# A change to a kernel

A Trainium2 kernel in Tile for eight cores. Each change is traced through the code before it is run; then its result is given, and at the end why.

## The inputs

From the reference program:

~~~python
D_MODEL = 1024
BATCH = 1
SEQ = 2048
DEPTH = 1
ATT_HEADS = 8
KV_HEADS = 2
GQA_GROUP = ATT_HEADS // KV_HEADS
HEAD_DIM = 64
ATT_WIDTH = ATT_HEADS * HEAD_DIM
KV_WIDTH = KV_HEADS * HEAD_DIM
WINDOW = 128
BLOCK = 128
SSM_WIDTH = D_MODEL - ATT_WIDTH
SSM_GROUP = 16
SSM_GROUPS = SSM_WIDTH // SSM_GROUP
SSM_STATE = 64
DT_MIN = 1e-3
DT_MAX = 1e-1
MIX_WIDTH = ATT_WIDTH + SSM_WIDTH
IN_WIDTH = ATT_WIDTH + 2 * KV_WIDTH + SSM_WIDTH
D_FF = 4 * D_MODEL
EPS = 1e-6
kernel_name = "hymba_style_swa_s5_hybrid_encoder"
_drawn_inputs = setup_float32
def setup_float32(seed: int = 0) -> dict:
    key = jax.random.key(0)
    ks = jax.random.split(key, 20)
    nrm = jax.random.normal
    f32 = jnp.float32
    x = nrm(ks[0], (BATCH, SEQ, D_MODEL), f32)
    norm1 = 1.0 + 0.05 * nrm(ks[1], (DEPTH, D_MODEL), f32)
    w_in = nrm(ks[2], (DEPTH, D_MODEL, IN_WIDTH), f32) * D_MODEL ** -0.5
    q_gain = 1.0 + 0.05 * nrm(ks[3], (DEPTH, HEAD_DIM), f32)
    k_gain = 1.0 + 0.05 * nrm(ks[4], (DEPTH, HEAD_DIM), f32)
    sink = 0.5 * nrm(ks[5], (DEPTH, ATT_HEADS), f32)
    lam_re = -0.5 + 0.01 * nrm(ks[6], (DEPTH, 2, SSM_GROUPS, SSM_STATE), f32)
    lam_im = (math.pi * jnp.arange(SSM_STATE, dtype=f32)
              + 0.01 * nrm(ks[7], (DEPTH, 2, SSM_GROUPS, SSM_STATE), f32))
    log_dt = jax.random.uniform(ks[8], (DEPTH, 2, SSM_GROUPS), f32,
                                minval=math.log(DT_MIN), maxval=math.log(DT_MAX))
    b_re = nrm(ks[9], (DEPTH, SSM_GROUPS, SSM_STATE, SSM_GROUP), f32) * (2 * SSM_GROUP) ** -0.5
    b_im = nrm(ks[10], (DEPTH, SSM_GROUPS, SSM_STATE, SSM_GROUP), f32) * (2 * SSM_GROUP) ** -0.5
    c_re = nrm(ks[11], (DEPTH, 2, SSM_GROUPS, SSM_GROUP, SSM_STATE), f32) * SSM_STATE ** -0.5
    c_im = nrm(ks[12], (DEPTH, 2, SSM_GROUPS, SSM_GROUP, SSM_STATE), f32) * SSM_STATE ** -0.5
    d_skip = nrm(ks[13], (DEPTH, SSM_WIDTH), f32)
    w_glu = nrm(ks[14], (DEPTH, SSM_WIDTH, 2 * SSM_WIDTH), f32) * SSM_WIDTH ** -0.5
    w_out = nrm(ks[15], (DEPTH, MIX_WIDTH, D_MODEL), f32) * (0.5 * MIX_WIDTH ** -0.5)
    norm2 = 1.0 + 0.05 * nrm(ks[16], (DEPTH, D_MODEL), f32)
    w_ff1 = nrm(ks[17], (DEPTH, D_MODEL, D_FF), f32) * D_MODEL ** -0.5
    w_ff2 = nrm(ks[18], (DEPTH, D_FF, D_MODEL), f32) * (0.5 * D_FF ** -0.5)
    return {"x": x, "norm1": norm1, "w_in": w_in, "q_gain": q_gain, "k_gain": k_gain,
            "sink": sink, "lam_re": lam_re, "lam_im": lam_im, "log_dt": log_dt,
            "b_re": b_re, "b_im": b_im, "c_re": c_re, "c_im": c_im, "d_skip": d_skip,
            "w_glu": w_glu, "w_out": w_out, "norm2": norm2, "w_ff1": w_ff1, "w_ff2": w_ff2}
def setup_float32(seed=0):
    import zlib
    import numpy as np
    out = dict(_drawn_inputs(seed))
    spreads = {}
    factors = {'norm1': 5.585,
     'q_gain': 8.0,
     'k_gain': 8.0,
     'sink': 8.0,
     'lam_re': 64.0,
     'lam_im': 17.989,
     'log_dt': 143.032,
     'b_re': 34.415,
     'b_im': 38.237,
     'c_re': 36.526,
     'c_im': 35.187,
     'norm2': 3.889}
    for name, (base, spread) in spreads.items():
        noise = np.random.default_rng([zlib.crc32(name.encode()), seed]).standard_normal(out[name].shape)
        drawn = base * np.exp(spread * noise) if base else spread * noise
        out[name] = __import__('jax').numpy.asarray(drawn.astype(out[name].dtype))
    for name, factor in factors.items():
        out[name] = (out[name] * factor).astype(out[name].dtype)
    return out
def setup_inputs():
    return {k: jnp.asarray(v).astype(jnp.bfloat16) for k, v in setup_float32(0).items()}
~~~

## The kernel

This version passes the check below. Parts that the changes do not touch are left out, as marked.

~~~python
import math
import numpy as np
import ml_dtypes
import concourse.bass as bass
from concourse import mybir
from concourse.replica_groups import get_cc_xor_peer_info
BF = mybir.dt.bfloat16
HF = mybir.dt.float16
F32 = mybir.dt.float32
ALU = mybir.AluOpType
ACTF = mybir.ActivationFunctionType
POOL = mybir.EngineType.Pool
SPE = mybir.EngineType.SP
GROUPS = [list(range(8))]
CORES = ("core_a", "core_b", "hbm")
EPS = 1e-6
MAGIC = 12582912.0
INV2PI = 1 / (2 * math.pi)
C1 = 6.28125
C2 = 2 * math.pi - C1
TRIG = "trig_and_small"
ETAB = "exp_and_others"
GC = math.sqrt(2 / math.pi)
NLE = "natural_log_exp_and_others"
NK = 36
def input_shard_spec():
    return {
        "x": (None, CORES, None),
        "lam_re": (None, None, CORES, None),
        "lam_im": (None, None, CORES, None),
        "log_dt": (None, None, CORES),
        "b_re": (None, CORES, None, None),
        "b_im": (None, CORES, None, None),
        "c_re": (None, None, CORES, None, None),
        "c_im": (None, None, CORES, None, None),
        "d_skip": (None, CORES),
    }
# ... lines 38 to 43 left out
    ident = np.eye(128, dtype=np.float32)
# ... lines 45 to 64 left out
def kernel(tc, ins, outs):
# ... lines 66 to 68 left out
    NCF = cf_np.shape[1]
# ... lines 70 to 74 left out
    kd_d = nc.dram_tensor("kd_scratch", [4, 16, 496], BF)
    gate_d = nc.dram_tensor("gate_scratch", [2, 16], BF)
    x = ins["x"]
    w1_d = ins["w_ff1"]
    w2_d = ins["w_ff2"]
    V, S, T, P, SP = nc.vector, nc.scalar, nc.tensor, nc.gpsimd, nc.sync
    def tt(o, a, b, op, eng=V):
        eng.tensor_tensor(o, a, b, op)
    with (
        tc.sbuf_pool(name="keep", bufs=1) as K_,
        tc.psum_pool(name="ps", bufs=1) as psp,
    ):
        def bank(name, shape, dt=F32):
            return psp.tile(shape, dt, name=name, tag="bank", bufs=3)
        def hold(name, shape, n, dt=F32):
            return psp.tile(shape, dt, name=name, tag=f"hold{n}", bufs=1)
        act = S.activation
        table = S.preload_act_table_set
        cb = K_.tile([128, 640], BF, name="cb")
        ident = cb[:, 0:128]
        bones = cb[:, 128:256]
        ndist = cb[:, 256:640]
        epst = K_.tile([128, 1], F32, name="epst")
        hpi = K_.tile([128, 1], F32, name="hpi")
        zz = K_.tile([128, 512], BF, name="zz")
        xo = K_.tile([128, 2, 1024], BF, name="xo")
        xmid = K_.tile([128, 2, 1024], F32, name="xmid")
        h2T = K_.tile([128, 8, 256], BF, name="h2T")
        g2c = K_.tile([128, 8], BF, name="g2c")
        g2f = K_.tile([128, 8], F32, name="g2f")
        ms2 = K_.tile([128, 4], F32, name="ms2")
        rs2 = K_.tile([128, 2], F32, name="rs2")
        with (
            tc.sbuf_pool(name="early", bufs=1) as E,
            tc.sbuf_pool(name="mid", bufs=1) as D_,
            tc.manual_schedule(),
            nc.allow_non_contiguous_dma("small parameter loads"),
        ):
            wiu = E.tile([128, 8, 512], BF, name="wiu")
            wikv = E.tile([128, 8, 256], BF, name="wikv")
            wiq = E.tile([128, 8, 4, 128], BF, name="wiq")
            hT = E.tile([128, 8, 256], HF, name="hT")
            identh = D_.tile([128, 128], HF, name="identh")
            wg = D_.tile([128, 4, 1024], BF, name="wg")
            wo = D_.tile([128, 8, 1024], BF, name="wo")
            edge = D_.tile([128, 2], F32, name="edge")
            qkg = E.tile([128, 2], BF, name="qkg")
            snk = D_.tile([128, 8], BF, name="snk")
            hf = D_.tile([128, 20], F32, name="hf")
            g1c = E.tile([128, 8], BF, name="g1c")
            r16 = E.tile([128, 4], F32, name="r16")
            tabh = E.tile([128, 2, 4, 128], HF, name="tabh")
            gg = E.tile([128, 2, 4, 17, 16], BF, name="gg")
            eT = E.tile([128, 16, 128], BF, name="eT")
            M = E.tile([128, 4, 272], BF, name="M")
            kvn = D_.tile([128, 4, 256], HF, name="kvn")
            ms = E.tile([128, 2], F32, name="ms")
            rs = E.tile([128, 2], F32, name="rs")
            g1f = E.tile([128, 8], F32, name="g1f")
            qn = D_.tile([128, 4, 256], HF, name="qn")
            U = E.tile([128, 8, 128], BF, name="U")
            X = E.tile([128, 2, 4, 130], BF, name="X")
            with tc.sbuf_pool(name="setup", bufs=1) as U_:
                cnt = [0]
                def small(shape, dt=F32):
                    cnt[0] += 1
                    return U_.tile(shape, dt, name=f"sm{cnt[0]}")
                stk = U_.tile([128, 2, 2, 64], BF, name="stk")
                lam = U_.tile([128, 2, 4], BF, name="lam")
                bri = U_.tile([128, 2, 2, 16], BF, name="bri")
                ldt = U_.tile([128, 2, 2, 2], BF, name="ldt")
                dsk = U_.tile([128, 4], BF, name="dsk")
                dskE = U_.tile([128, 4, 16], BF, name="dskE")
                bb = U_.tile([128, 176], BF, name="bb")
                bb4 = bb[:, 0:128].rearrange("p (r d h) -> p r d h", r=2, d=4)
                cf = U_.tile([128, NCF], BF, name="cf")
# ... lines 151 to 155 left out
                V.memset(bb[:, 128:176], 0.0)
                wi_v = ins["w_in"][0].rearrange("(kt p) n -> p kt n", p=128)
                for t in range(2):
                    SP.dma_start(out=xo[:, t, :], in_=x[0, t * 128:(t + 1) * 128, :])
                SP.dma_start(out=ldt[:].rearrange("p D P g -> p (D P g)"),
                             in_=ins["log_dt"][0].rearrange("D g -> (D g)").unsqueeze(0).to_broadcast([128, 8]))
                for ri, nm in ((0, "re"), (1, "im")):
                    SP.dma_start(out=lam[:, ri], in_=ins["lam_" + nm][0].rearrange("D (P g) p -> (g p) (D P)", g=2))
                SP.dma_start(out=cf[:], in_=cf_d[0:1, :].to_broadcast([128, NCF]))
                SP.dma_start(out=identh[:], in_=idh_d[:, :])
                P.dma_start(out=g1c[:], in_=ins["norm1"][0].rearrange("(k p) -> p k", p=128))
                for ri, nm in ((0, "re"), (1, "im")):
                    P.dma_start(out=stk[:, ri], in_=ins["c_" + nm][0].rearrange("D m h p -> (D m h) p").unsqueeze(1).to_broadcast([128, 2, 64]))
                for ri, nm in ((0, "re"), (1, "im")):
                    P.dma_start(out=bri[:, ri], in_=ins["b_" + nm][0].rearrange("(P g) p h -> (g p) P h", g=2))
                for kh in range(2):
                    SP.dma_start(out=wiu[:, kh * 4:kh * 4 + 4, :], in_=wi_v[:, kh * 4:kh * 4 + 4, 768:1280])
                SP.dma_start(out=cb[:], in_=cb_d[:, :])
                pid = P.partition_id()
                P.dma_start(out=edge[:], in_=edge_d[bass.ds(pid, 1)].rearrange("a p e -> (a p) e"))
                SP.dma_start(out=wikv[:], in_=wi_v[:, :, 512:768])
                SP.dma_start(out=hf[:], in_=hf_d[:, :])
                for h in range(2):
                    SP.dma_start(out=qkg[h * 64:(h + 1) * 64, 0:1], in_=ins["q_gain"][0].unsqueeze(1))
                    SP.dma_start(out=qkg[h * 64:(h + 1) * 64, 1:2], in_=ins["k_gain"][0].unsqueeze(1))
                for i in range(2):
                    for v in range(2):
                        SP.dma_start(out=wiq[:, :, i, v * 64:(v + 1) * 64], in_=wi_v[:, :, (v * 4 + i) * 64:(v * 4 + i + 1) * 64])
                SP.dma_start(out=snk[:], in_=ins["sink"][0:1, :].to_broadcast([128, 8]))
                for a in range(2):
                    SP.dma_start(out=dsk[a * 64:a * 64 + 16], in_=ins["d_skip"][0].rearrange("(g h) -> h g", g=4))
                SP.dma_start(out=g2c[:], in_=ins["norm2"][0].rearrange("(k p) -> p k", p=128))
                psz = hold("warm", [128, 512], 0)
                for _ in range(11):
                    T.matmul(psz[:], zz[:, 0:128], zz[:], start=True, stop=True)
                us = E.tile([128, 2, 512], BF, name="us")
                uc = E.tile([128, 2, 8, 64], BF, name="uc")
                dE = D_.tile([128, 2, 384], BF, name="dE")
                cm1 = tc.collective(replica_groups=GROUPS, shared_outs=[uc[:]], sems=1)
                cc1 = cm1.__enter__()
                P.memset(X[:, :, :, 0:1], 0.0)
                P.memset(X[:, :, :, 129:130], 0.0)
                P.memset(kvn[:, 0], 0.0)
                P.memset(kvn[:, 3], 0.0)
                junk = [E.tile([128, 1024], BF, name=f"junk{t}") for t in range(2)]
                h = [E.tile([128, 1024], HF, name=f"h{t}") for t in range(2)]
                act(junk[0][:], xo[:, 0, :], ACTF.Square, scale=1 / 32.0, accum_out=ms[:, 0:1])
                V.tensor_tensor_reduce(junk[1][:], xo[:, 1, :], xo[:, 1, :], 1.0 / 1024.0, 0.0, ALU.mult, ALU.add, ms[:, 1:2])
                dt_t = small([128, 2, 2, 2])
                def rsqrt_of(o, i):
                    act(o, i, ACTF.Ln, bias=epst[:])
                    act(o, o, ACTF.Exp, scale=-0.5)
                def scaled_rows(t):
                    V.tensor_scalar(h[t][:], xo[:, t, :], rs[:, t:t + 1], None, ALU.mult)
                pst = [None, None]
                def row_transposes(t):
                    pst[t] = bank("tp", [128, 8, 128], HF)
                    for k in range(8):
                        T.transpose(pst[t][:, k, :], h[t][:, k * 128:(k + 1) * 128], identh[:])
                def hT_out(t):
                    tok = slice(t * 128, (t + 1) * 128)
                    tt(hT[:, 0:5, tok], pst[t][:, 0:5], g1f[:, 0:5].unsqueeze(2).to_broadcast([128, 5, 128]), ALU.mult)
                    for k in range(5, 8):
                        act(hT[:, k, tok], pst[t][:, k], ACTF.Copy, scale=g1f[:, k:k + 1])
                lr, li = lam[:, 0], lam[:, 1]
                aw = small([128, 2, 4])
                a_t, w_t = aw[:, 0], aw[:, 1]
                cfk = cf[:, 0:4 * NK].rearrange("p (d k) -> p d k", d=4)
                cfn = cf[:, 4 * NK:].rearrange("p (D n) -> p D n", D=2).unsqueeze(2).to_broadcast([128, 2, 2, 128])
                ea = U_.tile([128, 4, NK], F32, name="ea")
                kq, wr, phi, phi16, tmp4 = (small([128, 4]) for _ in range(5))
                ang, rnd, aba = (U_.tile([128, 4, NK], F32, name=n_) for n_ in ("ang", "rnd", "aba"))
                angn, rndn = (U_.tile([128, 4, 128], F32, name=n_) for n_ in ("angn", "rndn"))
                ax, am1, s2, den = (small([128, 4]) for _ in range(4))
                ab, lsq, p1, p2, z = (small([128, 2, 4]) for _ in range(5))
                TWO_PI = 2 * math.pi * (1 - 1e-6)
                sc = U_.tile([128, 2, 4, NK], F32, name="sc")
                cc_ = U_.tile([128, 2, 4, 16], BF, name="cc_")
                cn = U_.tile([128, 4, 16], BF, name="cn")
                pwE = U_.tile([128, 2, 4, 16], BF, name="pwE")
                pwG = U_.tile([128, 2, 4, 17], BF, name="pwG")
                pwEx = U_.tile([128, 2, 4, 16, 16], BF, name="pwEx")
                pwGx = U_.tile([128, 2, 4, 17, 16], BF, name="pwGx")
                pa, pb = (U_.tile([128, 2, 4, 16], F32, name=f"pab{i}") for i in range(2))
                ee = U_.tile([128, 2, 4, 16, 16], BF, name="ee")
                ug = E.tile([128, 2, 4, 8, 16], BF, name="ug")
# ... lines 242 to 262 left out
                def horner(k):
                    V.scalar_tensor_tensor(am1[:], am1[:], 1 / math.factorial(k), ax[:], ALU.add, ALU.mult)
                def doubling():
                    V.scalar_tensor_tensor(am1[:], am1[:], 2.0, am1[:], ALU.add, ALU.mult)
# ... lines 267 to 293 left out
                def u_proj(t):
                    ps = psu[t] = hold("u", [128, 512], 1 + t)
                    for k in range(8):
                        T.matmul(ps[:], hT[:, k, t::2], wiu[:, k, :], start=(k == 0), stop=(k == 7))
# ... lines 298 to 303 left out
                def u_send(t):
                    return cc1.remote_dma_broadcast_einops(
                        uc[:, t], us[:, t, :], remote_sem=cc1.sems[0],
                        rearrange="R (c s) (S j) -> S (R c) s j", sizes=dict(s=8, j=64))
                n_u = u_send(0)
                P.tensor_scalar(rndn[:], angn[:], MAGIC, MAGIC, ALU.add, ALU.subtract)
                def powers(o, a, b):
                    tt(o[:], sc[:, :, :, a:b], ea[:, :, a:b].unsqueeze(1).to_broadcast([128, 2, 4, b - a]), ALU.mult)
                def spread(o, i, ri):
                    K = i.shape[3]
                    S.copy(o[:, ri].rearrange("p d s h -> p (d s) h"),
                           i[:, ri].rearrange("p d s -> p (d s)").unsqueeze(2).to_broadcast([128, 4 * K, 16]))
# ... lines 316 to 335 left out
                tt(bb4[:, 0], pa[:, 0], pb[:, 1], ALU.subtract)
                tt(bb4[:, 1], pa[:, 1], pb[:, 0], ALU.add)
                spread(pwEx, pwE, 1)
                S.copy(us[:, 1, :], psu[1][:])
                n_u += u_send(1)
                tt(angn[:], angn[:], rndn[:], ALU.subtract, P)
# ... lines 342 to 346 left out
                for g2 in range(2):
                    r = slice(g2 * 64, g2 * 64 + 64)
                    S.copy(cc_[r], psc[r].rearrange("p r (d g h) -> p r d g h", g=2, h=16)[:, :, :, g2])
                act(tabh[:, 0], angn[:], ACTF.Sin, scale=TWO_PI)
                act(rndn[:], angn[:], ACTF.Abs)
                act(tabh[:, 1], rndn[:], ACTF.Sin, scale=-TWO_PI, bias=hpi[:])
                SP.dma_start(out=gate_d[0:1, :], in_=uc[0:1, 0, 0, 0:16])
                for i in range(2, 4):
                    for v in range(2):
                        SP.dma_start(out=wiq[:, :, i, v * 64:(v + 1) * 64], in_=wi_v[:, :, (v * 4 + i) * 64:(v * 4 + i + 1) * 64])
                SP.dma_start(out=wg[:], in_=ins["w_glu"][0].rearrange("(m p) n -> p m n", p=128))
                SP.dma_start(out=wo[:, 4:8, :], in_=ins["w_out"][0, 512:1024, :].rearrange("(k p) n -> p k n", p=128))
                def product(eng, pw, xx, K, nm):
                    sh = [128, 4, K, 16]
                    t = U_.tile(sh, BF, name=nm, tag=nm, bufs=2)
                    eng.tensor_tensor(t[:], pw, xx.unsqueeze(2).to_broadcast(sh), ALU.mult)
                    return t
                pse = [None, None]
                def e_mul(ri):
                    t1 = product(V, pwEx[:, 1], bb4[:, ri], 16, "oEa")
                    t2 = product(V, pwEx[:, 0], bb4[:, 1 - ri], 16, "oEb")
                    tt(ee[:, ri], t1[:], t2[:], ALU.subtract if ri == 0 else ALU.add)
                def e_transposes(ri):
                    ps = pse[ri] = bank("eTp", [128, 8, 128], BF)
                    for j in range(8):
                        dp, t = j // 2, j % 2
                        T.transpose(ps[:, j, :], ee[:, ri, dp, t * 8:(t + 1) * 8, :].rearrange("p s h -> p (s h)"), ident)
                def e_out(ri):
                    S.copy(eT[:, ri * 8:(ri + 1) * 8, :], pse[ri][:])
                psq = [None, None]
                def q_proj(i):
                    ih, i2 = i // 2, i % 2
                    if i2 == 0:
                        psq[ih] = hold("qp", [128, 2, 256], ih)
                    for k in range(8):
                        T.matmul(psq[ih][:, i2, :], wiq[:, k, i, :], hT[:, k, :], start=(k == 0), stop=(k == 7))
                psk = hold("kp", [128, 256], 3)
                for k in range(8):
                    T.matmul(psk[:], wikv[:, k, 0:128], hT[:, k, :], start=(k == 0), stop=(k == 7))
                psv = hold("vp", [128, 2, 128], 4)
                for t in range(2):
                    for k in range(8):
# ... lines 389 to 399 left out
                for t in range(2):
                    V.tensor_copy(ug[:, t], uc[:, t].rearrange("p s (g h) -> p g s h", g=4))
                    for g in range(4):
                        T.transpose(psu2[:, t * 4 + g, :], ug[:, t, g].rearrange("p s h -> p (s h)"), ident)
                q_proj(1)
                e_mul(1)
# ... lines 406 to 417 left out
                qg = E.tile([128, 4], F32, name="qg")
                qf = E.tile([128, 2], F32, name="qf")
                snf = D_.tile([128, 8], F32, name="snf")
                hn, sqs = {}, {}
                def head_norm_sq(key, ps, n):
                    sq = sqs[key] = E.tile([128, 512], BF, name="sq", tag="sq", bufs=3)
                    S.activation(sq[:, 0:n], ps, ACTF.Square)
                def head_norm_a(key, n):
                    p2_ = bank("hn", [128, 512])
                    T.matmul(p2_[:, 0:n], bones, sqs[key][:, 0:n], start=True, stop=True)
                    rq = hn[key] = E.tile([128, 512], F32, name="rqn", tag="rqn", bufs=3)
                    act(rq[:, 0:n], p2_[:, 0:n], ACTF.Ln, bias=epst[:])
                    act(rq[:, 0:n], rq[:, 0:n], ACTF.Exp, scale=-0.5)
                def q_norm_b(ih):
                    for j in range(2):
                        c = slice(j * 256, (j + 1) * 256)
                        V.scalar_tensor_tensor(qn[:, ih * 2 + j, :], psq[ih][:, j, :], qg[:, ih * 2 + j:ih * 2 + j + 1], hn[f"q{ih}"][:, c],
                                               ALU.mult, ALU.mult)
                table(NLE)
                head_norm_sq("k", psk[:], 256)
                psb = [None, None]
                def b_proj(D):
                    ps = psb[D] = bank("bp", [128, 2, 2, 128])
                    for PP in range(2):
                        dp = D * 2 + PP
                        for ri in range(2):
                            for g2 in range(2):
                                for t in range(2):
                                    T.matmul(ps[g2 * 64:(g2 + 1) * 64, PP, ri, :], eT[:, ri * 8 + dp * 2 + t, g2 * 64:(g2 + 1) * 64],
                                             U[:, t * 4 + PP * 2 + g2, :], start=(t == 0), stop=(t == 1))
                b_proj(0)
                b_proj(1)
                bc = lambda a: a.unsqueeze(2).to_broadcast([128, 2, 2, 128])
                ysc = [None, None]
                bcp = E.tile([128, 2, 2, 128], BF, name="bcp")
                rot = {}
                def rotate(D):
                    d = slice(2 * D, 2 * D + 2)
                    mc = rot[D] = E.tile([128, 2, 2, 128], BF, name="mc", tag="mc", bufs=2)
                    mS = E.tile([128, 2, 2, 128], BF, name="mS", tag="mS", bufs=2)
                    src = psb[0] if D == 0 else bcp
                    tt(mc[:], src[:], bc(tabh[:, 1, d]), ALU.mult)
                    tt(mS[:], src[:], bc(tabh[:, 0, d]), ALU.mult)
                    tt(mc[:, :, 0], mc[:, :, 0], mS[:, :, 1], ALU.add)
                    tt(mc[:, :, 1], mc[:, :, 1], mS[:, :, 0], ALU.subtract)
                def scan(D):
                    y = ysc[D] = E.tile([128, 2, 2, 128], BF, name="ysc", tag="ysc", bufs=2)
                    st = slice(None, None, -1) if D else slice(None)
                    for PP in range(2):
                        dp = D * 2 + PP
                        for ri in range(2):
                            V.tensor_tensor_scan(y[:, PP, ri, st], r16[:, dp:dp + 1].to_broadcast([128, 128]), rot[D][:, PP, ri, st], 0.0,
                                                 ALU.mult, ALU.add)
                def unrotate(D, eng):
                    d = slice(2 * D, 2 * D + 2)
                    y = ysc[D]
                    qc = E.tile([128, 2, 2, 128], BF, name="qc", tag="qc", bufs=2)
                    qs = E.tile([128, 2, 2, 128], BF, name="qs", tag="qs", bufs=2)
                    tt(qc[:], y[:], bc(tabh[:, 1, d]), ALU.mult, eng)
                    tt(qs[:], y[:], bc(tabh[:, 0, d]), ALU.mult, eng)
                    tt(X[:, 0, d, 1:129], qc[:, :, 0], qs[:, :, 1], ALU.subtract, eng)
                    tt(X[:, 1, d, 1:129], qs[:, :, 0], qc[:, :, 1], ALU.add, eng)
# ... lines 480 to 483 left out
                kd = U_.tile([128, 2, 496], BF, name="kd")
# ... lines 485 to 532 left out
                yr = D_.tile([128, 2, 8, 64], BF, name="yr")
# ... lines 534 to 538 left out
                tt(snf[:], snk[:], hf[:, 4:12], ALU.mult)
                q_norm_b(0)
                q_norm_b(1)
                unrotate(1, V)
                table(ETAB)
            with tc.sbuf_pool(name="att", bufs=1, reuse_waits="tile") as A_:
                attT = D_.tile([128, 4, 256], BF, name="attT")
                mx, nmx, esk, den_ = (A_.tile([128, 2, 8], F32, name=n_) for n_ in ("mx", "nmx", "esk", "den_"))
                chunks = [(b, kv) for b in range(2) for kv in range(2)]
                sbs, prs, pTs, pvs = {}, {}, {}, {}
                sps = {}
                def a_sp(c_, i):
                    b, kv = chunks[c_]
                    r = slice(kv * 64, kv * 64 + 64)
                    ps = sps[c_, i] = bank("sp", [128, 384])
                    T.matmul(ps[:], qn[r, i, b * 128:(b + 1) * 128], kvn[r, b:b + 3, 0:128], start=True, stop=True)
                def a_ttr(c_, i):
                    b, kv = chunks[c_]
                    if i == 0:
                        sbs[c_] = A_.tile([128, 4, 384], F32, name="sb", tag="sb", bufs=2)
                    c = slice(kv * 4 + i, kv * 4 + i + 1)
                    V.tensor_tensor_reduce(sbs[c_][:, i], sps[c_, i][:], dE[:, b, :], 1.0, snf[:, c], ALU.add, ALU.max, mx[:, b, c])
                def a_max(c_):
                    b, kv = chunks[c_]
                    hs = slice(kv * 4, kv * 4 + 4)
                    tt(nmx[:, b, hs], mx[:, b, hs], hf[:, 12 + kv * 4:16 + kv * 4], ALU.mult)
                    tt(esk[:, b, hs], snk[:, hs], nmx[:, b, hs], ALU.add)
                def a_exp1(c_, i):
                    b, kv = chunks[c_]
                    hs = slice(kv * 4, kv * 4 + 4)
                    if i == 0:
                        prs[c_] = A_.tile([128, 4, 384], HF, name="pr", tag="pr", bufs=2)
                        act(esk[:, b, hs], esk[:, b, hs], ACTF.Exp)
                    hd = kv * 4 + i
                    c = slice(hd, hd + 1)
                    act(prs[c_][:, i], sbs[c_][:, i], ACTF.Exp, bias=nmx[:, b, c], scale=2.0 ** -(hd + 1), accum_out=den_[:, b, c])
                def a_exp(c_):
                    for i in range(4):
                        a_exp1(c_, i)
                dgs = {}
                def a_norm(c_):
                    b, kv = chunks[c_]
                    hs = slice(kv * 4, kv * 4 + 4)
                    tt(den_[:, b, hs], den_[:, b, hs], esk[:, b, hs], ALU.add)
                    V.reciprocal(den_[:, b, hs], den_[:, b, hs])
                    for i in range(4):
                        hd = kv * 4 + i
                        dg = dgs[c_, i] = A_.tile([128, 128], HF, name="dg", tag="dg", bufs=8)
                        (P if i == 3 else V).tensor_scalar(dg[:], identh[:], den_[:, b, hd:hd + 1], None, ALU.mult)
                pts = {}
                def a_tr(c_, i):
                    pr = prs[c_]
                    i2 = i % 2
                    if i == 0:
                        pTs[c_] = []
                    if i2 == 0:
                        pTs[c_].append(A_.tile([128, 2, 3, 128], HF, name="pT", tag="pT", bufs=4))
                    pt = pts[c_, i] = bank("pt", [128, 3, 128])
                    for j in range(3):
                        T.matmul(pt[:, j, :], pr[:, i, j * 128:(j + 1) * 128], dgs[c_, i][:], start=True, stop=True)
                def a_cp(c_, i, eng=None):
                    (V.tensor_copy if i % 2 else S.copy)(pTs[c_][i // 2][:, i % 2], pts[c_, i][:])
                def a_transpose(c_):
                    for i in range(4):
                        a_tr(c_, i)
                        a_cp(c_, i)
                def a_pv(c_):
                    b, kv = chunks[c_]
                    r = slice(kv * 64, kv * 64 + 64)
                    if c_ == 2:
                        pvs[b] = hold("pv", [128, 4, 128], 2)
                    for ip in range(2):
                        for j in range(3):
                            T.matmul(pvs[b][r, ip * 2:ip * 2 + 2, :], kvn[:, b + j, 128 + kv * 64:192 + kv * 64], pTs[c_][ip][:, :, j, :],
                                     start=(j == 0), stop=(j == 2))
                def a_out(b):
                    V.tensor_copy(attT[:, :, b * 128:(b + 1) * 128], pvs[b][:])
                yg = E.tile([128, 2, 8, 4, 16], BF, name="yg")
# ... lines 617 to 636 left out
                def flat(t):
                    return t[:].rearrange("p g n -> p (g n)")
                def gelu_1(g2):
                    q = ysq[g2] = A_.tile([128, 2, 256], F32, name="ysq", tag="ysq", bufs=2)
                    act(q[:], psy[g2][:], ACTF.Square)
                def gelu_2(g2):
                    q = ysq[g2]
                    V.scalar_tensor_tensor(flat(q), flat(q), 1 / 0.044715, flat(psy[g2]), ALU.add, ALU.mult)
                def gelu_3(g2):
                    act(ysq[g2][:], ysq[g2][:], ACTF.Tanh, scale=GC * 0.044715)
                def gelu_4(g2):
                    pv = psy[g2][:].rearrange("p g (t h) -> p g t h", h=16)
                    qv = ysq[g2][:].rearrange("p g (t h) -> p g t h", h=16)
                    for t in range(2):
                        for PP in range(2):
                            V.scalar_tensor_tensor(yg[:, t, :, PP * 2 + g2, :], qv[:, PP, 15 - t::-2, :], 1.0, pv[:, PP, 15 - t::-2, :], ALU.add, ALU.mult)
                def fill(t, n):
                    for _ in range(n):
                        T.matmul(t[:], zz[:, 0:128], zz[:] if len(t.shape) == 2 else zz[:].rearrange("p (a b) -> p a b", a=t.shape[1]), start=True, stop=True)
                pso = {}
                def out_x1(t, hf_):
                    T.matmul(pso[t, hf_][:], ident, xo[:, t, hf_ * 512:(hf_ + 1) * 512], start=True, stop=False)
                def out_x(t):
                    for hf_ in range(2):
                        pso[t, hf_] = hold("wo", [128, 512], (3 if t == 0 else 0) + hf_)
                        out_x1(t, hf_)
# ... lines 663 to 675 left out
                gelu_2(1)
                a_sp(0, 3)
                a_sp(1, 0)
                a_sp(1, 1)
                fill(pvs[0], 12)
                a_ttr(0, 3)
                gelu_3(0)
                gelu_3(1)
# ... lines 684 to 692 left out
                cc3.wait_inc(cc3.sems[0], n, acquire=[yr[:]])
                cm3.__exit__(None, None, None)
                SP.dma_start(out=gate_d[1:2, :], in_=yr[0:1, 0, 0, 0:16])
                for kv in range(2):
                    SP.dma_start(out=wo[kv * 64:(kv + 1) * 64, 0:4, :],
                                 in_=ins["w_out"][0, kv * 256:(kv + 1) * 256, :].rearrange("(i d) n -> d i n", d=64))
                a_ttr(1, 0)
                a_ttr(1, 1)
                a_norm(0)
                a_sp(1, 2)
                a_sp(1, 3)
                a_ttr(1, 2)
                a_ttr(1, 3)
                a_max(1)
                yT = D_.tile([128, 4, 256], BF, name="yT")
                sT = D_.tile([128, 4, 256], BF, name="sT")
                xb = D_.tile([128, 2, 1024], BF, name="xb")
                psl = {}
                def glu_mm(n_):
                    if n_ > 1:
                        psl[n_] = hold("glu", [128, 2, 256], n_ % 2)
                    ps = psl[n_]
                    for z_ in (1, 0):
                        for m in range(4):
                            T.matmul(ps[:, z_, :], wg[:, m, z_ * 512 + n_ * 128:z_ * 512 + (n_ + 1) * 128], yT[:, m, :],
                                     start=(m == 0), stop=(m == 3))
                def glu_out(n_):
                    ps = psl[n_]
                    tg = D_.tile([128, 256], F32, name="tg", tag="tg", bufs=2)
                    act(tg[:], ps[:, 1, :], ACTF.Tanh)
                    V.scalar_tensor_tensor(sT[:, n_, :], tg[:], 1.0, ps[:, 0, :], ALU.add, ALU.mult)
                def out_ssm(t):
                    tok = slice(t * 128, (t + 1) * 128)
                    for hf_ in range(2):
                        cs = slice(hf_ * 512, (hf_ + 1) * 512)
                        for i in range(4):
                            T.matmul(pso[t, hf_][:], sT[:, i, tok], wo[:, 4 + i, cs], start=False, stop=False)
                def out_att(t):
                    tok = slice(t * 128, (t + 1) * 128)
                    for hf_ in range(2):
                        cs = slice(hf_ * 512, (hf_ + 1) * 512)
                        for i in range(4):
                            T.matmul(pso[t, hf_][:], attT[:, i, tok], wo[:, i, cs], start=False, stop=(i == 3))
                def xb_out(t):
                    S.copy(xb[:, t, 0:512], pso[t, 0][:])
                    V.tensor_copy(xb[:, t, 512:1024], pso[t, 1][:])
                def mid_out(t):
                    for hf_ in range(2):
                        cs = slice(hf_ * 512, (hf_ + 1) * 512)
                        ps = pso[t, hf_]
                        V.tensor_copy(xmid[:, t, cs], ps[:])
                        junk2 = D_.tile([128, 512], BF, name="junk2", tag="junk2", bufs=2)
                        S.activation(junk2[:], ps[:], ACTF.Square, scale=1 / 32.0, accum_out=ms2[:, t * 2 + hf_:t * 2 + hf_ + 1])
                def rs2_out(t):
                    tt(rs2[:, t:t + 1], ms2[:, 2 * t:2 * t + 1], ms2[:, 2 * t + 1:2 * t + 2], ALU.add)
                    V.tensor_scalar(rs2[:, t:t + 1], rs2[:, t:t + 1], EPS, None, ALU.add)
                    V.reciprocal(rs2[:, t:t + 1], rs2[:, t:t + 1])
                def h2_out(t):
                    tok = slice(t * 128, (t + 1) * 128)
                    ps = bank("h2p", [128, 8, 128], BF)
                    for k in range(8):
                        T.transpose(ps[:, k, :], xb[:, t, k * 128:(k + 1) * 128], ident)
                    tt(h2T[:, 0:5, tok], ps[:, 0:5], g2f[:, 0:5].unsqueeze(2).to_broadcast([128, 5, 128]), ALU.mult)
                    for k in range(5, 8):
                        act(h2T[:, k, tok], ps[:, k], ACTF.Copy, scale=g2f[:, k:k + 1])
                V.tensor_copy(g2f[:], g2c[:])
                psl[0] = hold("glu", [128, 2, 256], 0)
                psl[1] = hold("glu", [128, 2, 256], 1)
                a_tr(0, 0)
                a_cp(0, 0)
                a_tr(0, 1)
                a_cp(0, 1)
                psg = bank("yTp", [128, 2, 4, 128], BF)
                for t in range(2):
                    yv = yr[:, t].rearrange("p R j -> p (R j)")
                    for m in range(4):
                        T.transpose(psg[:, t, m, :], yv[:, m * 128:(m + 1) * 128], ident)
                act(yT[:, :, 0::2], psg[:, 0], ACTF.Copy, scale=0.25)
                V.tensor_scalar(yT[:, :, 1::2], psg[:, 1], 0.25, None, ALU.mult)
                a_tr(0, 2)
# ... lines 773 to 776 left out
                a_exp1(1, 1)
                a_sp(2, 0)
                fill(psl[0], 2)
                glu_mm(0)
                a_sp(2, 1)
                glu_mm(1)
                a_sp(2, 2)
                a_ttr(2, 0)
                a_ttr(2, 1)
                glu_out(0)
                a_exp1(1, 2)
                a_ttr(2, 2)
                glu_out(1)
                glu_mm(2)
                a_exp1(1, 3)
                a_sp(2, 3)
                glu_mm(3)
                a_norm(1)
                glu_out(2)
                a_ttr(2, 3)
                a_max(2)
                glu_out(3)
                for hf_ in range(2):
                    pso[1, hf_] = hold("wo", [128, 512], hf_)
                a_transpose(1)
                a_pv(0)
                a_sp(3, 0)
                out_ssm(0)
                a_exp(2)
                a_ttr(3, 0)
                a_pv(1)
                a_sp(3, 1)
                a_sp(3, 2)
                a_sp(3, 3)
                a_ttr(3, 1)
                a_out(0)
                a_ttr(3, 2)
                fill(pso[1, 0], 2)
                out_x1(1, 0)
                out_x1(1, 1)
                out_att(0)
                a_ttr(3, 3)
                a_max(3)
                a_exp1(3, 0)
# ... lines 821 to 830 left out
                a_tr(2, 3)
                a_cp(2, 3)
                a_exp1(3, 3)
                h2_out(0)
                a_pv(2)
                out_ssm(1)
                a_norm(3)
                a_transpose(3)
                a_pv(3)
                a_out(1)
                out_att(1)
                xb_out(1)
                h2_out(1)
                for t in range(2):
                    mid_out(t)
                    rs2_out(t)
        with tc.sbuf_pool(name="late", bufs=1, reuse_waits="tile") as L:
            w1 = [L.tile([128, 8, 512], BF, name=f"w1_{j}") for j in range(8)]
            w2 = [[L.tile([128, 8, 512], BF, name=f"w2_{c}_{q}") for q in range(4)] for c in range(2)]
            h1 = L.tile([128, 32, 256], BF, name="h1")
            GR = [(0, 0, 0, 512), (1, 0, 0, 512), (0, 1, 0, 512), (1, 1, 0, 256), (1, 1, 256, 256)]
            og = [L.tile([128, 8, w], BF, name=f"og{i}") for i, (_, _, _, w) in enumerate(GR)]
            oo = [L.tile([128, w], BF, name=f"oo{i}") for i, (_, _, _, w) in enumerate(GR)]
            w1_v = w1_d[0].rearrange("(kt p) f -> p kt f", p=128)
            for j in range(8):
                SP.dma_start(out=w1[j][:], in_=w1_v[:, :, j * 512:(j + 1) * 512])
            w2_v = w2_d[0].rearrange("(q f p) n -> q p f n", p=128, q=4)
            for c in range(2):
                for q in range(4):
                    SP.dma_start(out=w2[c][q][:], in_=w2_v[q][:, :, c * 512:(c + 1) * 512])
            for fp in range(16):
                ps = bank("f1", [128, 2, 256]) if fp % 2 else hold("f1", [128, 2, 256], 2 + fp // 2 % 3)
                for f2 in range(2):
                    f = fp * 2 + f2
                    for k in range(8):
                        T.matmul(ps[:, f2, :], w1[f // 4][:, k, (f % 4) * 128:(f % 4 + 1) * 128], h2T[:, k, :],
                                 start=(k == 0), stop=(k == 7))
                rl = L.tile([128, 2, 256], F32, name="rl", tag="rl", bufs=2)
                S.activation(rl[:], ps[:], ACTF.Relu)
                V.tensor_tensor(h1[:, fp * 2:fp * 2 + 2, :], rl[:], rl[:], ALU.mult)
            outv = out[0].rearrange("(r t p) n -> t p r n", r=8, t=2)
            with tc.collective(replica_groups=GROUPS, shared_outs=[g[:] for g in og], sems=len(GR), alternate_barrier_sems=True) as cc:
                for gi, (t, c, o0, w) in enumerate(GR):
                    cs = slice(c * 512 + o0, c * 512 + o0 + w)
                    ps = bank("f2", [128, 512]) if gi % 2 else hold("f2", [128, 512], 2 + gi // 2 % 3)
                    for f in range(32):
                        T.matmul(ps[:, 0:w], h1[:, f, t * 128:(t + 1) * 128], w2[c][f // 8][:, f % 8, o0:o0 + w], start=(f == 0), stop=(f == 31))
                    o, g, sem = oo[gi], og[gi], cc.sems[gi]
                    V.scalar_tensor_tensor(o[:], ps[:, 0:w], rs2[:, t:t + 1], xmid[:, t, cs], ALU.mult, ALU.add)
                    for arm in tc.SwitchCoreId([POOL, SPE], n=128):
                        r = arm.logical % 8
                        if r == 0:
                            cc.wait_entry_barrier(synchronizes=[g[:, 1:8]])
                            cc.wait_inc(sem, 4 * 8 + 3 * 16, acquire=[g[:, 1:8]])
                            SP.dma_start(out=outv[t][:, 0, cs], in_=o[:])
                            SP.dma_start(out=outv[t][:, 1:8, cs], in_=g[:, 1:8])
                        else:
                            p = get_cc_xor_peer_info(arm.logical, r, node_id_4=arm.node_id_4)
# ... lines 889 to 891 left out
~~~

## The check

Each version is built for the chip and then run in the instruction-level simulator with its race detector on. The run must end, and the outputs must be finite and agree with the reference within bounds. A version can fail by a data race, a semaphore race, a deadlock, NaN or inf, wrong values, a read of memory that it has not written, or a refusal by the build. The simulator fills memory that was never written with NaN and refuses most reads of bytes that still belong to an earlier tile. Tile gives a tile its slot at its first write; tiles of one tag take their slots in the order in which the code first writes them, while other ready work may be reordered; a deadlock over slots is found when the kernel is built.

## Change 1, to the kernel above

~~~diff
--- before.py
+++ after.py
@@ -101,6 +101,9 @@
         xmid = K_.tile([128, 2, 1024], F32, name="xmid")
         h2T = K_.tile([128, 8, 256], BF, name="h2T")
         g2c = K_.tile([128, 8], BF, name="g2c")
+        h1 = K_.tile([128, 32, 256], BF, name="h1")
+        NE = 3
+        w1_v = w1_d[0].rearrange("(kt p) f -> p kt f", p=128)
         g2f = K_.tile([128, 8], F32, name="g2f")
         ms2 = K_.tile([128, 4], F32, name="ms2")
         rs2 = K_.tile([128, 2], F32, name="rs2")
@@ -116,6 +119,7 @@
             hT = E.tile([128, 8, 256], HF, name="hT")
             identh = D_.tile([128, 128], HF, name="identh")
             wg = D_.tile([128, 4, 1024], BF, name="wg")
+            w1e = [D_.tile([128, 8, 512], BF, name=f"w1e_{j}") for j in range(NE)]
             wo = D_.tile([128, 8, 1024], BF, name="wo")
             edge = D_.tile([128, 2], F32, name="edge")
             qkg = E.tile([128, 2], BF, name="qkg")
@@ -696,6 +700,8 @@
                 for kv in range(2):
                     SP.dma_start(out=wo[kv * 64:(kv + 1) * 64, 0:4, :],
                                  in_=ins["w_out"][0, kv * 256:(kv + 1) * 256, :].rearrange("(i d) n -> d i n", d=64))
+                for j in range(NE):
+                    SP.dma_start(out=w1e[j][:], in_=w1_v[:, :, j * 512:(j + 1) * 512])
                 a_ttr(1, 0)
                 a_ttr(1, 1)
                 a_norm(0)
@@ -747,14 +753,19 @@
                     tt(rs2[:, t:t + 1], ms2[:, 2 * t:2 * t + 1], ms2[:, 2 * t + 1:2 * t + 2], ALU.add)
                     V.tensor_scalar(rs2[:, t:t + 1], rs2[:, t:t + 1], EPS, None, ALU.add)
                     V.reciprocal(rs2[:, t:t + 1], rs2[:, t:t + 1])
+                psh = {}
+                def h2_transposes(t):
+                    psh[t] = bank("h2p", [128, 8, 128], BF)
+                    for k in range(8):
+                        T.transpose(psh[t][:, k, :], xb[:, t, k * 128:(k + 1) * 128], ident)
+                def h2_scale(t):
+                    tok = slice(t * 128, (t + 1) * 128)
+                    tt(h2T[:, 0:5, tok], psh[t][:, 0:5], g2f[:, 0:5].unsqueeze(2).to_broadcast([128, 5, 128]), ALU.mult)
+                    for k in range(5, 8):
+                        act(h2T[:, k, tok], psh[t][:, k], ACTF.Copy, scale=g2f[:, k:k + 1])
                 def h2_out(t):
-                    tok = slice(t * 128, (t + 1) * 128)
-                    ps = bank("h2p", [128, 8, 128], BF)
-                    for k in range(8):
-                        T.transpose(ps[:, k, :], xb[:, t, k * 128:(k + 1) * 128], ident)
-                    tt(h2T[:, 0:5, tok], ps[:, 0:5], g2f[:, 0:5].unsqueeze(2).to_broadcast([128, 5, 128]), ALU.mult)
-                    for k in range(5, 8):
-                        act(h2T[:, k, tok], ps[:, k], ACTF.Copy, scale=g2f[:, k:k + 1])
+                    h2_transposes(t)
+                    h2_scale(t)
                 V.tensor_copy(g2f[:], g2c[:])
                 psl[0] = hold("glu", [128, 2, 256], 0)
                 psl[1] = hold("glu", [128, 2, 256], 1)
@@ -799,16 +810,16 @@
                 for hf_ in range(2):
                     pso[1, hf_] = hold("wo", [128, 512], hf_)
                 a_transpose(1)
+                a_sp(3, 0)
+                a_sp(3, 1)
                 a_pv(0)
-                a_sp(3, 0)
                 out_ssm(0)
                 a_exp(2)
                 a_ttr(3, 0)
+                a_ttr(3, 1)
                 a_pv(1)
-                a_sp(3, 1)
                 a_sp(3, 2)
                 a_sp(3, 3)
-                a_ttr(3, 1)
                 a_out(0)
                 a_ttr(3, 2)
                 fill(pso[1, 0], 2)
@@ -834,31 +845,54 @@
                 h2_out(0)
                 a_pv(2)
                 out_ssm(1)
+                psf = {}
+                def ff1_mm(t, q, f0, f1):
+                    for f in range(f0, f1):
+                        for k in range(8):
+                            T.matmul(psf[t, q][:, f, :], w1e[q][:, k, f * 128:(f + 1) * 128], h2T[:, k, t * 128:(t + 1) * 128],
+                                     start=(k == 0), stop=(k == 7))
+                def ff1_out(t, q):
+                    rl = D_.tile([128, 4, 128], F32, name="rle", tag="rle", bufs=2)
+                    act(rl[:], psf[t, q][:], ACTF.Relu)
+                    tt(h1[:, q * 4:q * 4 + 4, t * 128:(t + 1) * 128], rl[:], rl[:], ALU.mult)
                 a_norm(3)
                 a_transpose(3)
+                mid_out(0)
+                psf[0, 0] = hold("f1e", [128, 4, 128], 3)
+                ff1_mm(0, 0, 0, 3)
                 a_pv(3)
+                ff1_mm(0, 0, 3, 4)
                 a_out(1)
                 out_att(1)
                 xb_out(1)
-                h2_out(1)
-                for t in range(2):
-                    mid_out(t)
-                    rs2_out(t)
+                psf[0, 1] = hold("f1e", [128, 4, 128], 4)
+                ff1_mm(0, 1, 0, 2)
+                h2_transposes(1)
+                h2_scale(1)
+                ff1_out(0, 0)
+                ff1_mm(0, 1, 2, 4)
+                ff1_out(0, 1)
+                for t, q, n in ((0, 2, 2), (1, 0, 3), (1, 1, 4), (1, 2, 2)):
+                    psf[t, q] = hold("f1e", [128, 4, 128], n)
+                    ff1_mm(t, q, 0, 4)
+                    ff1_out(t, q)
+                    if q == 0:
+                        mid_out(1)
+                rs2_out(0)
+                rs2_out(1)
         with tc.sbuf_pool(name="late", bufs=1, reuse_waits="tile") as L:
-            w1 = [L.tile([128, 8, 512], BF, name=f"w1_{j}") for j in range(8)]
+            w1 = {j: L.tile([128, 8, 512], BF, name=f"w1_{j}") for j in range(NE, 8)}
             w2 = [[L.tile([128, 8, 512], BF, name=f"w2_{c}_{q}") for q in range(4)] for c in range(2)]
-            h1 = L.tile([128, 32, 256], BF, name="h1")
             GR = [(0, 0, 0, 512), (1, 0, 0, 512), (0, 1, 0, 512), (1, 1, 0, 256), (1, 1, 256, 256)]
             og = [L.tile([128, 8, w], BF, name=f"og{i}") for i, (_, _, _, w) in enumerate(GR)]
             oo = [L.tile([128, w], BF, name=f"oo{i}") for i, (_, _, _, w) in enumerate(GR)]
-            w1_v = w1_d[0].rearrange("(kt p) f -> p kt f", p=128)
-            for j in range(8):
+            for j in range(NE, 8):
                 SP.dma_start(out=w1[j][:], in_=w1_v[:, :, j * 512:(j + 1) * 512])
             w2_v = w2_d[0].rearrange("(q f p) n -> q p f n", p=128, q=4)
             for c in range(2):
                 for q in range(4):
                     SP.dma_start(out=w2[c][q][:], in_=w2_v[q][:, :, c * 512:(c + 1) * 512])
-            for fp in range(16):
+            for fp in range(2 * NE, 16):
                 ps = bank("f1", [128, 2, 256]) if fp % 2 else hold("f1", [128, 2, 256], 2 + fp // 2 % 3)
                 for f2 in range(2):
                     f = fp * 2 + f2
~~~

### Trace

1. Diff, in order:
- `keep` gains `h1` [128,32,256] BF, plus `NE = 3` and an earlier `w1_v`.
- `mid` gains `w1e_0..2`, each [128,8,512] BF.
- SP gains three loads of `w1e` after the `wo` loads.
- `h2_out` splits into `h2_transposes` and `h2_scale`, using tag `bank`.
- `a_sp(3,0)`, `a_sp(3,1)` and `a_ttr(3,1)` move earlier.
- The tail gains `ff1_mm`/`ff1_out` into PSUM tags `hold2`, `hold3`, `hold4`, and SBUF tag `rle` with two buffers. `mid_out` and `rs2_out` move.
- `late` loses `h1` and three `w1` tiles, and its FF1 loop starts at fp=6.

2. Who writes `w1e` before FF1 reads it? `SP.dma_start(out=w1e[j][:], in_=w1_v[:, :, j * 512:(j + 1) * 512])` fills tile j whole. `ff1_mm` reads `w1e[q]` columns `f*128..f*128+127` for q=0..2, f=0..3, which is inside 512. The same global feature was `w1[f // 4]` before, so block q feeds `h1[:, q*4:q*4+4]`. The late loop from fp=6 starts at f=12 with `w1[3]`, the first key of the dict. All 32 features are covered once per token block.

3. Does `h2T` exist in time? For t=0, `h2_out(0)` precedes `ff1_mm(0,0,0,3)`. For t=1, `h2_scale(1)` precedes the first call with t=1. Both halves of `xb` for t=1 come from `xb_out(1)`, ahead of `h2_transposes(1)`. The names and bytes agree.

4. Do the hold tags close?
- `psf[0,0]` takes hold3 after `pso[0,0]`, whose last printed reader is `mid_out(0)`, placed just before.
- `psf[0,1]` takes hold4 after `pso[0,1]`, with the same reader.
- `psf[0,2]` takes hold2 after `pvs[1]`, read by `a_out(1)`.
- `psf[1,0]` takes hold3 after `ff1_out(0,0)`.
- `psf[1,1]` takes hold4 after `ff1_out(0,1)`.
- `psf[1,2]` takes hold2 after `ff1_out(0,2)`.
- `pso[1,*]` stay in hold0/1 until `mid_out(1)`.

No wait points forward. Each tile is 4·128·4 = 2048 bytes, one bank.

5. Could one accumulation group damage another in the bank? In `psf[0,0]`, f=0 finishes its eight k before f=1 starts with `start=(k == 0)`. The Trainium skill's PSUM page says such a start clears written-bits over the bank and leaves data alone. Finished columns keep their sums, and no earlier group is resumed. `a_pv(3)` between f=2 and f=3 writes hold2, another bank. This closes.

6. Does the score reorder exhaust the three `bank` slots? After `a_transpose(1)`, `a_sp(3,0)` and `a_sp(3,1)` take two slots once the transposes' copies free them. `a_ttr(3,0)` and `a_ttr(3,1)` come before `a_sp(3,2)` and `a_sp(3,3)`, so at most two further tiles are then live. `sbs[3]` takes the slot of `sbs[1]`, whose exponentials are issued earlier. No cycle is seen.

7. Is the arithmetic of FF1 kept? `act(rl, ..., Relu)` then `rl*rl` into `h1` repeats the late form. `rs2_out(0)` and `rs2_out(1)` still run before the final `scalar_tensor_tensor`, after both `mid_out` calls filled `ms2`. Values agree.

8. Does the late phase fit? Large `keep` tiles: cb 1280, zz 1024, xo 4096, xmid 8192, h2T 4096, h1 16384 = 35072. Late: w1 40960, w2 65536, og 32768, oo 4096, rl 4096 = 147456. The sum is 182528, and it fits.

9. Does the phase with `early`, `mid` and `att` open fit? The `with` that opens `early` and `mid` closes only after the FF1 tail, so both coexist with `att`. The Trainium skill's SBUF page leaves 224−16 = about 208 KiB per partition.

`early`: wiu 8192, wikv 4096, wiq 8192, hT 4096, tabh 2048, gg 4352, eT 4096, M 2176, U 2048, X 2080, us 2048, uc 2048, junk 4096, h 4096, ug 2048, sq 3072, rqn 6144, bcp 1024, mc/mS/ysc/qc/qs 10240, yg 2048. Sum 78240.

10. `mid`: identh 256, wg 8192, wo 16384, kvn 2048, qn 2048, dE 1536, yr 2048, attT 2048, yT 2048, sT 2048, xb 4096, tg 2048, junk2 2048 = 46848. The change adds w1e 24576 and rle 4096, giving 75520.

`att`: sb 2·6144 = 12288, pr 6144, pT 6144, dg 2048, ysq 4096 = 30720.

Total 35072 + 78240 + 75520 + 30720 = 219552, which is about 6,700 bytes above that limit. Small tiles and any tile in omitted lines only add.

11. Was the count already over before the change? Subtracting 16384 + 24576 + 4096 = 45056 gives 174496, well inside, and the old late phase was 182528 + 24576 = 207104, also inside. So the counting method agrees with the passing kernel, and the growth crosses the limit.

12. Could dead `early` tiles be given back? Each has its own tag with its own slots, and the pool holds them until it closes. Nothing printed closes `early` before the tail. Per-tile release frees a slot for the same tag; w1e is another tag in another pool. The `setup` phase does not ease this: its printed tiles (pwEx 4096, pwGx 4352, ee 4096, oEa/oEb 8192, angn/rndn 4096, kd 1984 and others) reach about 34000 bytes, and with whole pools reserved that total is 222832.

13. _constants and y_proj are partly left out; nothing here rests on them. Data flow, banks and ordering close in steps 2 to 7. The one fault is space: three `w1e` tiles plus `h1` in `keep` push the attention phase about 6.4 KiB past the usable partition. That would be met at build, before any run. The remaining doubt is whether the allocator shares space between dead tags. The forecast is a refusal by the build.

Verdict before the run: the build refuses it (chance of passing: 30 in 100).

### Result

The version was refused by the build.

~~~text
ValueError: Not enough space for pool "setup" with 50.9375 kb per partition, max_allocated=0 in MemoryType.SB. There was 22.8125 kb per partition left
Pool allocated at kernel.py:155
~~~

## Trying a fix

Step 12 found this fault: it names `setup` as over the limit. The message says 50.9375 KiB needed, 22.8125 left, 28.125 short. The repair moves 30 KiB out of `mid`: dead `wiu` and `wiq` host two blocks; `att` takes `w1e_2`, `rle` and `junk2`.

~~~diff
--- before.py
+++ after.py
@@ -120,5 +120,4 @@
             identh = D_.tile([128, 128], HF, name="identh")
             wg = D_.tile([128, 4, 1024], BF, name="wg")
-            w1e = [D_.tile([128, 8, 512], BF, name=f"w1e_{j}") for j in range(NE)]
             wo = D_.tile([128, 8, 1024], BF, name="wo")
             edge = D_.tile([128, 2], F32, name="edge")
@@ -548,4 +547,6 @@
             with tc.sbuf_pool(name="att", bufs=1, reuse_waits="tile") as A_:
                 attT = D_.tile([128, 4, 256], BF, name="attT")
+                w1e_2 = A_.tile([128, 8, 512], BF, name="w1e_2")
+                w1e = [wiu[:], wiq[:].rearrange("p k i c -> p k (i c)"), w1e_2[:]]
                 mx, nmx, esk, den_ = (A_.tile([128, 2, 8], F32, name=n_) for n_ in ("mx", "nmx", "esk", "den_"))
                 chunks = [(b, kv) for b in range(2) for kv in range(2)]
@@ -702,5 +703,5 @@
                                  in_=ins["w_out"][0, kv * 256:(kv + 1) * 256, :].rearrange("(i d) n -> d i n", d=64))
                 for j in range(NE):
-                    SP.dma_start(out=w1e[j][:], in_=w1_v[:, :, j * 512:(j + 1) * 512])
+                    SP.dma_start(out=w1e[j], in_=w1_v[:, :, j * 512:(j + 1) * 512])
                 a_ttr(1, 0)
                 a_ttr(1, 1)
@@ -748,5 +749,5 @@
                         ps = pso[t, hf_]
                         V.tensor_copy(xmid[:, t, cs], ps[:])
-                        junk2 = D_.tile([128, 512], BF, name="junk2", tag="junk2", bufs=2)
+                        junk2 = A_.tile([128, 512], BF, name="junk2", tag="junk2", bufs=2)
                         S.activation(junk2[:], ps[:], ACTF.Square, scale=1 / 32.0, accum_out=ms2[:, t * 2 + hf_:t * 2 + hf_ + 1])
                 def rs2_out(t):
@@ -853,5 +854,5 @@
                                      start=(k == 0), stop=(k == 7))
                 def ff1_out(t, q):
-                    rl = D_.tile([128, 4, 128], F32, name="rle", tag="rle", bufs=2)
+                    rl = A_.tile([128, 4, 128], F32, name="rle", tag="rle", bufs=2)
                     act(rl[:], psf[t, q][:], ACTF.Relu)
                     tt(h1[:, q * 4:q * 4 + 4, t * 128:(t + 1) * 128], rl[:], rl[:], ALU.mult)
~~~

Taking 30 KiB out of `mid` leaves 52.8125 KiB, 1.875 above the need of `setup`. `att` grows to about 44.25 KiB in printed tiles, so about 8.5 remain for left-out ones. The projections that read `wiu` and `wiq` precede the new loads in the code, so Tile orders the overwrites. The risks are a larger left-out tile in `att`, or a fault in the reordered tail that the refusal hid; both look small. Chance of passing: 82 in 100.

The patched version passed the check.

The run confirms that the space now suffices and that no second fault hid behind the refusal; the patched version was not run on a chip. The patch cures the fault and keeps all three early blocks. It gives up freedom for their loads: blocks 0 and 1 wait for the last reads of `wiu` and `wiq`. Some projection calls are in left-out lines.

## Why change 1 failed

The builder reserves every pool whole while it is open, as the message's accounting bears out. Tiles in `keep` and `mid` therefore count at the opening of `setup`, even when they are first written after it closes. Before the change the same three pools were open there, but without the added 44 KiB `setup` fitted with 15.875 KiB to spare.

On a chip. The build refuses this version, so no program exists and nothing reaches a chip.

The trace in hindsight. The forecast was right. Steps 9 to 12 decided it: pools counted whole against about 208 KiB. Step 13 is false in naming "three `w1e` tiles plus `h1`" and the attention phase as the one fault. Its 6.4 KiB also counts the `rle` buffers, and although that phase is over the limit too, the refusal comes earlier, at `setup`, by 28800 bytes. Step 12 had that pool over the limit but ranked it second. Its "about 34000 bytes" is for printed tiles; the message gives 52160, the rest being in left-out lines. With a 208 KiB limit the message implies 189632 bytes for the three outer pools, against 188832 in the trace. The refusal settles the doubt about sharing between dead tags: the pools were counted whole. The patched version fits that count: two blocks are written out as views of `wiu` and `wiq`, and `w1e_2`, `rle` and `junk2` sit in `att`, which opens only after `setup` has closed.

To carry over. When a change adds tiles to a pool that stays open across several inner pools, add the growth to the peak of each inner pool, beginning with the first to open, even if the new tiles are first written much later.
